# A change to a kernel

A Trainium2 kernel in raw Bass. Each change is traced through the code before it is run; then its result is given, and at the end why.

## The inputs

From the reference program:

~~~python
D_MODEL = 1024
BATCH = 1
SEQ = 512
DEPTH = 2
D_RNN = 1024
RNN_BLOCKS = 16
RNN_BLOCK = D_RNN // RNN_BLOCKS
CONV_WIDTH = 4
LRU_C = 8.0
N_HEADS = 16
QK_NOPE = 64
QK_ROPE = 32
V_HEAD = 64
Q_LORA = 384
KV_LORA = 256
ROPE_THETA = 10000.0
Q_BLOCK = 128
D_MIX = N_HEADS * V_HEAD
IN_WIDTH = 2 * D_RNN + Q_LORA + KV_LORA + QK_ROPE + 2 * D_MIX
D_FF = 3 * D_MODEL
FFN_CONV_WIDTH = 3
ALPHA = (2 * DEPTH) ** 0.25
BETA = (8 * DEPTH) ** -0.25
EPS = 1e-6
NEG_INF = -1e30
HY_WIDTH = D_MODEL // 4
HY_GROUPS = 4
ATT_WIDTH = D_MODEL // 2
ATT_HEADS = 4
ATT_HEAD_DIM = ATT_WIDTH // (2 * ATT_HEADS)
POOL_WINDOWS = (2, 4, 8, 16)
POOL_WIDTH = D_MODEL - HY_WIDTH - ATT_WIDTH
POOL_GROUP = POOL_WIDTH // len(POOL_WINDOWS)
IN_WIDTH_2 = 3 * HY_WIDTH + 3 * ATT_WIDTH + POOL_WIDTH
ROPE_THETA_2 = 500000.0
ROPE_DIM = ATT_HEAD_DIM // 4
HY_EMB = 33
HY_BANDS = (HY_EMB - 1) // 2
HY_FILTER_HIDDEN = 64
HY_DECAY_TARGET = 1e-2
HY_FAST_DECAY = 0.3
HY_SLOW_DECAY = 1.5
HY_SHIFT = 0.0
def setup_inputs(seed=0):
    out = dict(first_inputs(seed))
    for name, value in second_inputs(seed + 1).items():
        if name != "x":
            out[name + "_2"] = value
    return out
def setup_inputs(seed=0):
    import zlib
    import numpy as np
    out = dict(_drawn_inputs(seed))
    spreads = {}
    factors = {'gx_b': 8.0,
     'ga_b': 27.099,
     'q_norm_g': 8.0,
     'kv_norm_g': 8.0,
     'ffn_conv_b': 3.672,
     'hy_conv_b_2': 3.948,
     'hy_fb1_2': 6.194,
     'hy_freq1_2': 5.392,
     'hy_fb2_2': 4.656,
     'hy_freq2_2': 5.101,
     'att_lq1_2': 7.924,
     'att_lk1_2': 5.522,
     'att_lk2_2': 11.13,
     'att_subln_g_2': 3.466,
     'pool_b_2': 7.706,
     'pool_scale_2': 4.454,
     'moe_bgc_2': 7.952,
     'moe_bgf_2': 25.298,
     'ple_bg_2': 26.165,
     'att_lq2_2': 4.401}
    for name, (base, spread) in spreads.items():
        noise = np.random.default_rng([zlib.crc32(name.encode()), seed]).standard_normal(out[name].shape)
        drawn = base * np.exp(spread * noise) if base else spread * noise
        out[name] = jnp.asarray(drawn.astype(out[name].dtype))
    for name, factor in factors.items():
        out[name] = (out[name] * factor).astype(out[name].dtype)
    return out
~~~

## The kernel

This version passes the check below. Parts that the changes do not touch are left out, as marked.

~~~python
from contextlib import ExitStack
from itertools import product
import numpy as np
import concourse.bass as bass
from concourse import mybir
F32 = mybir.dt.float32
F32R = mybir.dt.float32r
I32 = mybir.dt.int32
ALU = mybir.AluOpType
ACT = mybir.ActivationFunctionType
AXX = mybir.AxisListType.X
ds = bass.ds
P = 128
S = 512
D = 1024
DEPTH = 2
HEAD = 1
C8 = D // P
# ... lines 19 to 23 left out
FC = FF // P
# ... lines 25 to 68 left out
CST, NCST = columns([("ident", P), ("mask", P), ("invf", 1), ("sign", 1)])
class Count:
    def __init__(self, sem):
        self.sem, self.n, self.off = sem, 0, 0
# ... lines 73 to 98 left out
class Shared:
    def __init__(self, nc, mem, ps):
        self.ps = ps
        self.xh = mem.at("xh", 0, [P, C8, S], F32R)
# ... lines 103 to 108 left out
        self.ones_d = mem.at("ones_d", 207.25, [P, P])
        self.eps = mem.at("eps", 207.0625, [P, 4])
        self.tk = mem.at("tk_1", 207.125, [P, 6, 4])
# ... lines 112 to 115 left out
def split_unit(g, nc, sem, sh, slot, split_slot, n, apart=None):
# ... lines 117 to 161 left out
def three(nc, out, wh, wl, xh, xl, first, last, **kw):
    nc.tensor.matmul(out, wh, xh, start=first, stop=False, **kw)
    nc.tensor.matmul(out, wh, xl, start=False, stop=False, **kw)
    return nc.tensor.matmul(out, wl, xh, start=False, stop=last, **kw)
def unit_products(pe, nc, sem, sh, xh, xl, bank, n, parity, first=True, last=True, ready=None, order=range(8), apart=None):
    pe.wait_ge(sem["w_split"], n + 1)
    wh, wl = apart or (sh.wh[:, parity, :, :], sh.wl[:, parity, :, :])
    for k in order:
        if ready is not None and k in ready:
            pe.wait_ge(sem[ready[k][0]], ready[k][1])
        mm = three(nc, bank, wh[:, k, :], wl[:, k, :], xh[:, k, :], xl[:, k, :],
                   first and k == order[0], last and k == order[-1])
    mm.then_inc(sem["unit_done"], 1)
def two_units(pe, nc, sem, sh, xh, xl, banks, n, parity, ready, order=tuple(range(C8)), at_first=1):
    def high_rows(i, k):
        pe.wait_ge(sem["xh_ready"], ready + max(i + 1, at_first))
        if i == 0 and at_first > 1:
            pe.wait_ge(sem["xa_ready"], ready + at_first)
        for j in range(2):
            u = (parity + j) % 2
            nc.tensor.matmul(banks[j], sh.wh[:, u, k, :], xh[:, k, :], start=i == 0, stop=False, skip_group_check=True)
            nc.tensor.matmul(banks[j], sh.wl[:, u, k, :], xh[:, k, :], start=False, stop=False, skip_group_check=True)
    def low_rows(i, k):
        pe.wait_ge(sem["x_ready"], ready + i + 1)
        for j in range(2):
            u = (parity + j) % 2
            mm = nc.tensor.matmul(banks[j], sh.wh[:, u, k, :], xl[:, k, :], start=False, stop=i == C8 - 1, skip_group_check=True)
            if i == C8 - 1:
                mm.then_inc(sem["unit_done"], 1)
    pe.wait_ge(sem["w_split"], n + 2)
    for i, k in enumerate(order):
        high_rows(i, k)
        if i:
            low_rows(i - 1, order[i - 1])
    low_rows(C8 - 1, order[-1])
def counts(layer, per_layer):
# ... lines 198 to 204 stand in the diff
    ps_sum7, ps_sq7 = ps[:, 2, :], ps[:, 0, :]
    delta, square, var, std, rstd, part = (tk[:, n, :] for n in range(6))
    class Tensor:
        def first_mean(self, pe):
            pe.wait_ge(sem["z_ready"], z0 + 1)
            nc.tensor.matmul(ps_shift, ones_c, z[:, 0, :], start=True, stop=True).then_inc(sem["shift_mm"], 1)
        def sums(self, pe, filling=lambda step: None):
            def token_sums(out, src):
                for j in range(4):
                    mm = nc.tensor.matmul(out[:, j:j + 1], src[:, j * P:j * P + P], ones_d[:, 0:1], start=True, stop=True)
                return mm
            def every_channel(out, src):
                for j in range(4):
                    mm = nc.tensor.matmul(out[:, j * P:j * P + P], src[:, j:j + 1].to_broadcast([P, P]), ident, start=True, stop=True)
                return mm
            pe.wait_ge(sem["za_ready"], r + 1)
            token_sums(ps_sum, za).then_inc(sem["sum_part"], 1)
            filling(0)
            pe.wait_ge(sem["z_ready"], z0 + C8)
            token_sums(ps_sum7, z[:, C8 - 1, :]).then_inc(sem["sum_mm"], 1)
            pe.wait_ge(sem["sq_acc"], (r + 1) * (C8 - 2))
            token_sums(ps_sq, sqa).then_inc(sem["sqs_part"], 1)
            pe.wait_ge(sem["sq_part"], (r + 1) * C8)
            token_sums(ps_sq7, sqb[:, (C8 - 1) % 2, :]).then_inc(sem["sqs_mm"], 1)
            filling(1)
            pe.wait_ge(sem["delta_ready"], r + 1)
            every_channel(ps_delta, delta).then_inc(sem["delta_mm"], 1)
            pe.wait_ge(sem["rstd_there"], r + 1)
            every_channel(ps_rstd, rstd).then_inc(sem["rstd_mm"], 1)
            filling(2)
    class Vector:
        def before(self, dve, do, m):
            V = nc.vector
            if of_x:
# ... lines 239 to 241 left out
            dve.wait_ge(sem["t_ready"], t0 + m + 1)
            V.scalar_tensor_tensor(z[:, m, :], xl[:, m, :], ALPHA, ps_res, ALU.mult, ALU.add).then_inc(sem["t_taken"], 1)
            dve.wait_ge(sem["t_taken"], t0 + m + 1)
            if m >= 2:
                do(V.tensor_tensor(z[:, m, :], z[:, m, :], ps_shift, ALU.subtract))
        def add(self, dve, do, m, bank):
            V = nc.vector
            if of_x and m < 2:
                V.scalar_tensor_tensor(z[:, m, :], z[:, m, :], ALPHA, bank, ALU.mult, ALU.add).then_inc(sem["z_ready"], 1)
            else:
                V.tensor_tensor(z[:, m, :], z[:, m, :], bank, ALU.add).then_inc(sem["z_ready"], 1)
            dve.wait_ge(sem["z_ready"], z0 + m + 1)
            if m == 1:
                dve.wait_ge(sem["shift_mm"], r + 1)
                for k in range(2):
                    V.tensor_tensor(z[:, k, :], z[:, k, :], ps_shift, ALU.subtract).then_inc(sem["zs_ready"], 1)
                dve.wait_ge(sem["zs_ready"], 2 * (r + 1))
                do(V.tensor_tensor(za, z[:, 0, :], z[:, 1, :], ALU.add))
            elif m == 2:
                do(V.tensor_tensor(ps_acc, za, z[:, m, :], ALU.add))
            elif m == C8 - 2:
                V.tensor_tensor(za, z[:, m, :], ps_acc, ALU.add).then_inc(sem["za_ready"], 1)
            elif 2 < m < C8 - 2:
                do(V.tensor_tensor(ps_acc, z[:, m, :], ps_acc, ALU.add))
        def normalise(self, dve, do):
            V = nc.vector
            dve.wait_ge(sem["sum_part"], r + 1)
            do(V.tensor_copy(part, ps_sum[:, 0:4]))
            dve.wait_ge(sem["sum_mm"], r + 1)
            V.tensor_tensor(delta, part, ps_sum7[:, 0:4], ALU.add).then_inc(sem["delta_ready"], 1)
            do(V.tensor_tensor(ps_sum7[:, 4:8], part, ps_sum7[:, 0:4], ALU.add))
            dve.wait_ge(sem["delta_ready"], r + 1)
            do(V.tensor_tensor(square, delta, ps_sum7[:, 4:8], ALU.mult))
            dve.wait_ge(sem["sqs_part"], r + 1)
            do(V.tensor_tensor(square, ps_sq[:, 0:4], square, ALU.subtract))
            dve.wait_ge(sem["sqs_mm"], r + 1)
            V.tensor_tensor(var, square, ps_sq7[:, 0:4], ALU.add).then_inc(sem["var_ready"], 1)
            dve.wait_ge(sem["std_there"], r + 1)
            V.reciprocal(rstd, std).then_inc(sem["rstd_there"], 1)
            dve.wait_ge(sem["delta_mm"], r + 1)
            def centre(k):
                do(V.tensor_tensor(z[:, k, :], z[:, k, :], ps_delta, ALU.subtract))
            centre(0)
            centre(1)
# ... lines 286 to 291 stand in the diff
        def residual(self, act, m):
            if m:
                act.wait_ge(sem["t_taken"], t0 + m)
            nc.scalar.activation(ps_res, xh[:, m, :], ACT.Copy, scale=ALPHA).then_inc(sem["t_ready"], 1)
        def root_there(self, act):
            nc.scalar.activation(eps_copy, eps, ACT.Sqrt).then_inc(sem["sqrt_there"], 1)
        def squares(self, act, m):
            if m < 2:
                act.wait_ge(sem["zs_ready"], 2 * r + m + 1)
            else:
                act.wait_ge(sem["z_ready"], z0 + m + 1)
                act.wait_ge(sem["sq_acc"], r * (C8 - 2) + (m - 2 if m > 2 else 1))
            nc.scalar.activation(sqb[:, m % 2, :], z[:, m, :], ACT.Square).then_inc(sem["sq_part"], 1)
        def root(self, act):
            act.wait_ge(sem["var_ready"], r + 1)
            nc.scalar.activation(std, var, ACT.Sqrt, bias=eps).then_inc(sem["std_there"], 1)
# ... lines 308 to 314 stand in the diff
            if m:
                g.wait_ge(sem["sq_part"], r * C8 + m + 1)
            if m == 1:
                nc.gpsimd.tensor_tensor(sqa, sqb[:, 0, :], sqb[:, 1, :], ALU.add).then_inc(sem["sq_acc"], 1)
            if m > 1:
                g.wait_ge(sem["sq_acc"], r * (C8 - 2) + m - 1)
                nc.gpsimd.tensor_tensor(sqa, sqa, sqb[:, m % 2, :], ALU.add).then_inc(sem["sq_acc"], 1)
        def low_parts(self, g):
            for k in range(C8):
                g.wait_ge(sem["xa_ready"], x0 + k + 1)
                nc.gpsimd.tensor_tensor(xl[:, k, :], z[:, k, :], xh[:, k, :], ALU.subtract).then_inc(sem["x_ready"], 1)
    return Tensor(), Vector(), Scalar(), Pool()
def entry_sums(nc, sem, sh, r, x0, ident, ones_d, bias, shift_b, eps, sqb, sqa, tk):
    ps, z = sh.ps, sh.z
    ps_bias, ps_sums, ps_sq, ps_sq7, ps_delta = ps[:, 7, 256:256 + C8], ps[:, 1, 0:4 * C8], ps[:, 3, 0:4], ps[:, 2, 0:4], ps[:, 4, :]
    delta, square, var, std, rstd, part = (tk[:, n, :] for n in range(6))
    class Tensor:
        def mean_bias(self, pe):
            nc.tensor.matmul(ps_bias, ones_d, bias, start=True, stop=True).then_inc(sem["bias_mm"], 1)
        def sums(self, pe):
            def token_sums(out, src):
                for j in range(4):
                    mm = nc.tensor.matmul(out[:, j:j + 1], src[:, j * P:j * P + P], ones_d[:, 0:1], start=True, stop=True)
                return mm
            for k in range(C8):
                pe.wait_ge(sem["xa_ready"], x0 + k + 1)
                mm = token_sums(ps_sums[:, 4 * k:4 * k + 4], z[:, k, :])
            mm.then_inc(sem["sum_mm"], 1)
            pe.wait_ge(sem["sq_acc"], (r + 1) * (C8 - 2))
            token_sums(ps_sq, sqa).then_inc(sem["sqs_part"], 1)
            pe.wait_ge(sem["sq_part"], (r + 1) * C8)
            token_sums(ps_sq7, sqb[:, (C8 - 1) % 2, :]).then_inc(sem["sqs_mm"], 1)
            pe.wait_ge(sem["delta_ready"], r + 1)
            for j in range(4):
                nc.tensor.matmul(ps_delta[:, j * P:j * P + P], delta[:, j:j + 1].to_broadcast([P, P]), ident, start=True, stop=True)
    class Vector:
        def shift(self, dve, do):
            V = nc.vector
            dve.wait_ge(sem["bias_mm"], 1)
            do(V.reduce_sum(part[:, 0:1], ps_bias, AXX))
            do(V.tensor_scalar(shift_b, bias, part[:, 0:1], None, ALU.subtract))
# ... lines 356 to 367 left out
    class Scalar:
        def rows(self, act, gain, zn):
            def square(k):
                act.wait_ge(sem["xa_ready"], x0 + k + 1)
                if k >= 2:
                    act.wait_ge(sem["sq_acc"], r * (C8 - 2) + (k - 2 if k > 2 else 1))
                nc.scalar.activation(sqb[:, k % 2, :], z[:, k, :], ACT.Square).then_inc(sem["sq_part"], 1)
            for k in range(C8 + 1):
                if k < C8:
                    act.wait_ge(sem["zn_ready"], zn + k + 1)
                    nc.scalar.activation(z[:, k, :], z[:, k, :], ACT.Identity, scale=gain(k), bias=shift_b[:, k:k + 1]
                                         ).then_inc(sem["xa_ready"], 1)
                if k:
                    square(k - 1)
            act.wait_ge(sem["var_ready"], r + 1)
            nc.scalar.activation(std, var, ACT.Sqrt, bias=eps).then_inc(sem["std_there"], 1)
    class Pool:
        def add_squares(self, g):
            for m in range(1, C8 - 1):
                g.wait_ge(sem["sq_part"], r * C8 + m + 1)
                if m == 1:
                    nc.gpsimd.tensor_tensor(sqa, sqb[:, 0, :], sqb[:, 1, :], ALU.add).then_inc(sem["sq_acc"], 1)
                else:
                    g.wait_ge(sem["sq_acc"], r * (C8 - 2) + m - 1)
                    nc.gpsimd.tensor_tensor(sqa, sqa, sqb[:, m % 2, :], ALU.add).then_inc(sem["sq_acc"], 1)
    return Tensor(), Vector(), Scalar(), Pool()
def entry_norm(nc, sem, sh, ident, par, g0, b0, tk):
    ps, z, xh, xl = sh.ps, sh.z, sh.xh, sh.xl
    ps_delta, ps_rstd, rstd = ps[:, 4, :], ps[:, 5, :], tk[:, 4, :]
    def tensor(pe):
        for j in range(4):
            mm = nc.tensor.matmul(ps_rstd[:, j * P:j * P + P], rstd[:, j:j + 1].to_broadcast([P, P]), ident, start=True, stop=True)
        mm.then_inc(sem["in_rstd"], 1)
    def vector(dve, do):
        V = nc.vector
        for k in range(2):
            do(V.tensor_tensor(z[:, k, :], z[:, k, :], ps_delta, ALU.subtract))
# ... lines 405 to 417 stand in the diff
            g.wait_ge(sem["xa_ready"], k + 1)
            nc.gpsimd.tensor_tensor(xl[:, k, :], z[:, k, :], xh[:, k, :], ALU.subtract).then_inc(sem["x_ready"], 1)
    return tensor, vector, scalar, pool
LN_SEMS = ["z_ready", "sqrt_there", "xa_ready", "xh_ready", "x_ready"]
SHIFT_SEMS = ["shift_mm", "zs_ready", "t_ready", "t_taken", "sq_part", "sq_acc", "za_ready", "sum_part", "sum_mm", "sqs_part", "sqs_mm", "delta_ready", "var_ready",
              "std_there", "rstd_there", "delta_mm", "rstd_mm", "zn_ready"]
STREAM_SEMS = [f"w_in{j}" for j in range(RAW)] + ["w_turn", "w_hi", "w_split", "unit_done"]
def reduce_angle(dve, nc, step, r, ang, n):
    step.step(dve, nc.vector.tensor_scalar(n, ang, 1.0 / TWO_PI, MAGIC, ALU.mult, ALU.add))
    step.step(dve, nc.vector.tensor_scalar(n, n, -MAGIC, None, ALU.add))
    step.step(dve, nc.vector.scalar_tensor_tensor(r, n, -PI2_A, ang, ALU.mult, ALU.add))
    step.step(dve, nc.vector.scalar_tensor_tensor(r, n, -PI2_B, r, ALU.mult, ALU.add))
    step.step(dve, nc.vector.scalar_tensor_tensor(r, n, -PI2_C, r, ALU.mult, ALU.add))
    step.step(dve, nc.vector.tensor_scalar(r, r, PI_DOWN, -PI_DOWN, ALU.min, ALU.max))
def first_block(nc, mem, sh, d_x, d_pos, d_cst, d_w, d_gw, d_par, d_par2):
    with ExitStack() as ctx:
        ps, xh, xl = sh.ps, sh.xh, sh.xl
        at = mem.at
        qt = at("qt", 64, [P, 2, S])
        rt = at("rt", 68, [P, 2, S])
        kt = at("kt", 72, [P, 2, 2, S])
        hid_h = at("hid_h", 80, [P, FC, S], F32R)
        hid_l = at("hid_l", 128, [P, FC, S], F32R)
        gate_r = at("gate_r", 80, [P, C8, S])
        merged_h = at("merged_h", 80, [P, C8, S], F32R)
        rnn_in = at("rnn_in", 96, [P, C8, S])
        vals = at("vals", 112, [P, 4, D])
        merged_l = at("merged_l", 128, [P, C8, S], F32R)
        lat_h = at("lat_h", 144, [P, KVC + QC, S], F32R)
        lat_l = at("lat_l", 154, [P, KVC + QC, S], F32R)
        gw = at("gw", 64, [P, PAIRS, 2, 64])
        lat_sq = at("lat_sq", 166, [P, KVC + QC, S])
        av = at("av", 128, [P, PAIRS, S])
        m2a = at("m2a", 164, [P, EARLY, S])
# ... lines 452 to 465 left out
        cst, ones_d, eps, par2, tk, apart_next = sh.cst, sh.ones_d, sh.eps, sh.par2, sh.tk, sh.apart
# ... lines 467 to 470 left out
        sqb = at("sqb", 176, [P, 2, S])
        sqa = at("sqa", 180, [P, S])
        za = at("za", 182, [P, S])
        ones_c = at("ones_c", 203.1875, [P, P])
# ... lines 475 to 477 left out
        names = (STREAM_SEMS + SHIFT_SEMS + ["z_ready", "x_ready", "xa_ready", "xh_ready", "sqrt_there",
                 "gw_in", "par_in", "cst_in", "pos_in", "first_in0", "first_in1", "first_in2", "first_in3", "first_hi0", "first_hi1",
                 "first_xh", "first_xl", "consts", "x_in0", "x_in1", "x_in2", "x_in3",
                 "lat_evac", "x_tap", "conv_ready", "lat_sq", "lat_add", "lat_mm", "lat_std", "lat_rstd", "lat_scaled", "lat_high", "lat_ready",
                 "kpe_sum", "kpe_ready", "dve_step", "ang_ready", "sin_ready", "abs_ready", "expl_ready", "lru_ready", "half_ready",
                 "gate_mm", "gate_sig", "a_ready", "th_ready", "w1_ready", "m2_ready", "mu_ready", "g_ready", "rnn_done",
                 "v_mm", "v_ready", "q_mm", "k_mm", "qn_ready", "qr_ready", "k_ready", "s_mm", "nmax_ready", "p_ready",
                 "t_mm", "pt_ready", "pn_ready", "y_mm", "y_taken", "merged", "gb_sig", "ga_sig",
                 "ff_tap", "ff_conv", "ff_gelu", "ff_done", "bias_mm"])
        sem, sem_range = sems(nc, ctx, names)
        def chunk(t, k):
            return t[:, k, :] if isinstance(k, int) else t[:, ds(k, 1), :]
        def one(t, k):
            return t[:, k:k + 1] if isinstance(k, int) else t[:, ds(k, 1)]
        def col(layer, name, k=0):
            return one(pars[layer], k + PAR1[name][0])
        SCORE_BANK, SCORE_AT = (0, 0, 1, 2), (0, P, 0, 0)
        PB_AT = (7 * P, 8 * P, 4 * P, 0)
        PT_KEYS = (0, 4 * P, 7 * P, 9 * P)
        PT_DONE = ((4, 0, 4, (0,)), (3, 4, 3, (1,)), (5, 7, 3, (2, 3)))
        ORDER = (3, 2, 0, 1)
        def gate_unit(p, which):
            base = U_ATT + PER_PAIR * p
            return base + which + (1 if p < PAIRS - 1 else 0)
        def qk_unit(p):
            return U_ATT + PER_PAIR * (p - 1) if p else U_QK0
        def g_unit(m):
            return U_G + m + (1 if m >= EARLY else 0)
        def x_bank(m):
            return (U_X + m) % 4
        def v_bank(t):
            return (t + 2) % 4
        def g_bank(m):
            return (m + 2) % 4 if m < EARLY else (4, 3)[m - EARLY]
        def m2(p):
            return m2a[:, p, :] if p < EARLY else m2b[:, p - EARLY, :]
        ident = cst[:, CST["ident"][0]:CST["ident"][0] + P]
        mask = cst[:, CST["mask"][0]:CST["mask"][0] + P]
        norms = [shifted_norm(nc, sem, sh, 2 * layer + n, (2 * layer + n) * C8, (2 * layer + n) * C8, layer * C8, ident, ones_c[:, :],
                              ones_d[:, :], eps[:, 3:4], eps[:, 2:3],
                              lambda k, layer=layer, n=n: col(layer, f"ln{n + 1}_g", k), lambda k, layer=layer, n=n: col(layer, f"ln{n + 1}_b", k),
                              sqb, sqa[:, :], za[:, :], tk, n == 1) for layer in range(DEPTH) for n in range(2)]
        ln2_b = PAR1["ln2_b"][0]
        entry = entry_sums(nc, sem, sh, 2 * DEPTH, (2 * DEPTH - 1) * C8, ident, ones_d[:, :], pars[DEPTH - 1][:, ln2_b:ln2_b + C8],
                           shift_b[:, :], eps[:, 0:1], sqb, sqa[:, :], tk)
        pos = at("pos", 196, [P, S], I32)
        with nc.Block() as block:
            @block.sync
            def _(sp):
                def load_rows(q):
                    sp.dma_start(sh.z[:, 2 * q:2 * q + 2, :], d_x[:, 2 * q:2 * q + 2, :]).then_inc(sem[f"x_in{q}"], 16)
                def load_first(j):
                    sp.dma_start(sh.ring[:, j, :], d_w[j:j + 1].rearrange("a p n -> p (a n)")).then_inc(sem[f"first_in{j}"], 16)
                load_rows(0)
                sp.wait_ge(sem["x_in0"], 16)
                load_rows(1)
                load_first(1)
                sp.wait_ge(sem["x_in1"], 16)
                load_rows(2)
                load_rows(3)
                sp.wait_ge(sem["x_in2"], 16)
                load_first(2)
                sp.dma_start(cst[:, :], d_cst).then_inc(sem["cst_in"], 16)
                sp.dma_start(pos[:, :], d_pos).then_inc(sem["pos_in"], 16)
                load_first(3)
                for layer in range(DEPTH):
                    sp.dma_start(pars[layer][:, :], d_par[layer:layer + 1].rearrange("a p n -> p (a n)")).then_inc(sem["par_in"], 16)
                for layer in range(DEPTH):
                    at = counts(layer, PER1)
                    gates_from = U_X // 2
                    if layer:
                        stream_units(sp, sem, sh.ring, d_w, 0, layer * U1, layer * U1 + gates_from)
                        sp.wait_ge(sem["x_ready"], at("x_ready", 0))
                    else:
                        sp.wait_ge(sem["first_xl"], C8)
                    sp.dma_start(gw[:, :, :, :], d_gw[layer * PAIRS:layer * PAIRS + PAIRS].rearrange("a p (k m) -> p a k m", m=64)
                                 ).then_inc(sem["gw_in"], 16)
                    stream_units(sp, sem, sh.ring, d_w, 0, layer * U1 + (gates_from if layer else 0), layer * U1 + U_DOWN + 3 * DOWN_PER)
                    if layer == DEPTH - 1:
# ... lines 557 to 563 left out
            def _(g):
                nc.gpsimd.memset(ones_d[:, :], 1.0 / D).then_inc(sem["consts"], 1)
                nc.gpsimd.memset(ones_c[:, :], 1.0 / P).then_inc(sem["consts"], 1)
                nc.gpsimd.memset(eps[:, 3:4], EPS1).then_inc(sem["consts"], 1)
                nc.gpsimd.memset(eps[:, 0:1], LN_EPS).then_inc(sem["consts"], 1)
                nc.gpsimd.memset(eps[:, 1:2], 1e-6).then_inc(sem["consts"], 1)
# ... lines 570 to 606 left out
            def _(pe):
                pe.sem_inc(sem["unit_done"], SPLIT)
                for layer in range(DEPTH):
                    at = counts(layer, PER1)
                    def unit(bank, n, parity, xh=sh.xh, xl=sh.xl, **kw):
                        unit_products(pe, nc, sem, sh, xh, xl, bank, at("w_split", n), parity, **kw)
                    if layer:
                        two_units(pe, nc, sem, sh, xh, xl, (ps[:, 0, :], ps[:, 1, :]), layer * U1, 0, at("x_ready", -C8))
# ... lines 615 to 621 left out
                    def latent_sums():
                        for n, k in enumerate((0, KVC)):
                            pe.wait_ge(sem["lat_add"], at("lat_add", n + 1))
                            nc.tensor.matmul(ps[:, 4 + n, :], ones_d[:, :], lat_sq[:, k, :], start=True, stop=True
# ... lines 626 to 680 left out
                    def half_gate(bank, n, half):
                        if half == 0:
                            pe.wait_ge(sem["w_split"], at("w_split", n + 1))
                        for k in range(4 * half, 4 * half + 4):
                            mm = three(nc, bank, sh.wh[:, n % 2, k, :], sh.wl[:, n % 2, k, :], xh[:, k, :], xl[:, k, :],
# ... lines 686 to 698 left out
                    def turn(h):
# ... lines 700 to 704 left out
                        for bank, first, _, keys in PT_DONE:
                            if bank == 5 and h >= 2 and h % 2 == 0:
                                pe.wait_ge(sem["y_taken"], at("y_taken", h // 2))
                            for j in keys:
                                for b in range(j, 4):
                                    to = PT_KEYS[j] - first * P + (b - j) * P
                                    mm = nc.tensor.transpose(ps[:, bank, to:to + P], pb[:, h % 2, PB_AT[b] + j * P:PB_AT[b] + j * P + P], ident)
# ... lines 712 to 796 left out
                    two_units(pe, nc, sem, sh, xh, xl, (ps[:, 0, :], ps[:, 1, :]), at("w_split", U_UP), U_UP % 2, at("x_ready", 0))
# ... lines 798 to 820 left out
            def _(act):
# ... lines 822 to 824 left out
                for k in range(C8):
                    act.wait_ge(sem[f"x_in{k // 2}"], 16)
                    nc.scalar.activation(xh[:, k, :], sh.z[:, k, :], ACT.Copy).then_inc(sem["first_xh"], 1)
# ... lines 828 to 830 left out
                for layer in range(DEPTH):
                    at = counts(layer, PER1)
                    act.wait_ge(sem["abs_ready"], at("abs_ready", 1))
                    nc.scalar.activation(lru[:, 1, :], lru[:, 0, :], ACT.Exp, scale=-1.0).then_inc(sem["expl_ready"], 1)
# ... lines 835 to 844 left out
                    def rnn_gates(p):
# ... lines 846 to 851 left out
                        nc.scalar.activation(tx[upper, i, :], ps[upper, 6, :], ACT.Tanh, scale=0.5, bias=x_bias[upper, :])
                        act.wait_ge(sem["gate_mm"], at("gate_mm", 2 * p + 2))
                        nc.scalar.activation(tx[lower, i, :], ps[lower, 7, :], ACT.Tanh, scale=0.5, bias=x_bias[lower, :]
# ... lines 855 to 857 left out
                        nc.scalar.activation(ta[upper, i, :], ps[lower, 6, :], ACT.Tanh, scale=0.5, bias=a_bias[lower, :])
                        nc.scalar.activation(ta[lower, i, :], ps[upper, 7, :], ACT.Tanh, scale=0.5, bias=a_bias[upper, :]
                                             ).then_inc(sem["gate_sig"], 1)
                        act.wait_ge(sem["gate_sig"], at("gate_sig", 2 * p + 2))
                        nc.scalar.activation(av[:, p, :], ta[:, i, :], ACT.Exp, scale=lru[:, 5, p:p + 1], bias=lru[:, 5, p:p + 1]
                                             ).then_inc(sem["a_ready"], 1)
                        act.wait_ge(sem["a_ready"], at("a_ready", 2 * p + 1))
                        nc.scalar.activation(ta[:, i, :], ta[:, i, :], ACT.Tanh, scale=lru[:, 4, p:p + 1], bias=lru[:, 4, p:p + 1]
                                             ).then_inc(sem["th_ready"], 1)
                        nc.scalar.activation(m2(p), av[:, p, :], ACT.Square).then_inc(sem["a_ready"], 1)
                    for m in range(C8):
                        act.wait_ge(sem["unit_done"], at("unit_done", SPLIT + U_X + m + 1))
                        nc.scalar.activation(rnn_in[:, m, :], ps[:, x_bank(m), :], ACT.Identity, scale=col(layer, "conv_w", 3 * C8 + m),
                                             bias=col(layer, "conv_b", m)).then_inc(sem["x_tap"], 1)
                        if m == 0:
                            for n, (bank, width) in enumerate(((4, KVC * P), (5, QC * P))):
                                act.wait_ge(sem["lat_mm"], at("lat_mm", n + 1))
                                nc.scalar.activation(stat[:, n, :], ps[:, bank, :], ACT.Sqrt, scale=float(D) / width,
                                                     bias=eps[:, 3:4]).then_inc(sem["lat_std"], 1)
# ... lines 877 to 897 left out
                    def evac_q(h, bank):
# ... lines 899 to 902 left out
                        nc.scalar.activation(qt[0:64, h % 2, :], ps[0:64, bank, :], ACT.Copy, scale=SCALE1).then_inc(sem["qn_ready"], 1)
# ... lines 904 to 907 left out
                    def expo(h):
                        for i, b in enumerate(ORDER):
                            act.wait_ge(sem["nmax_ready"], at("nmax_ready", 4 * h + (i + 1 if i < 2 else 4)))
                            n, c = (b + 1) * P, h % 4 * 4 + b
                            nc.scalar.activation(pb[:, h % 2, PB_AT[b]:PB_AT[b] + n], ps[:, SCORE_BANK[b], SCORE_AT[b]:SCORE_AT[b] + n],
                                                 ACT.Exp, bias=small[:, 1, c:c + 1], accum_out=small[:, 2, c:c + 1]
# ... lines 914 to 931 left out
                    for p in range(PAIRS):
# ... lines 933 to 943 left out
                        nc.scalar.activation(tb[:, :], ps[:, 6, :], ACT.Tanh, scale=0.5).then_inc(sem["gb_sig"], 1)
                        evac_pt(h + 1)
                        act.wait_ge(sem["unit_done"], at("unit_done", SPLIT + gate_unit(p, 1) + 1))
                        nc.scalar.activation(tga[:, :], ps[:, 7, :], ACT.Tanh, scale=0.5).then_inc(sem["ga_sig"], 1)
# ... lines 948 to 957 left out
                    with act.Fori(0, FC // 4) as i:
                        for j in range(4):
                            f = i * 4 + j
                            act.wait_ge(sem["ff_done"], at("ff_done", HEAD + (f - 1 if j else f)))
                            for half in range(2):
                                act.wait_ge(sem["unit_done"], at("unit_done", SPLIT + f * 2 + (U_UP + half + 1)))
                                nc.scalar.activation(taps[:, j % 2, half, :], ps[:, 2 * j + half, :], ACT.Identity,
                                                     scale=col(layer, "ffw", f + (2 * 2 * FC + half * FC)),
                                                     bias=col(layer, "ffb", f + half * FC)).then_inc(sem["ff_tap"], 1)
# ... lines 967 to 979 left out
            def _(dve):
# ... lines 981 to 986 left out
                for k in range(C8):
                    dve.wait_ge(sem["first_xh"], k + 1)
                    nc.vector.tensor_tensor(xl[:, k, :], sh.z[:, k, :], xh[:, k, :], ALU.subtract).then_inc(sem["first_xl"], 1)
# ... lines 990 to 1003 left out
                for layer in range(DEPTH):
                    at = counts(layer, PER1)
                    V = nc.vector
                    par = pars[layer]
# ... lines 1008 to 1011 left out
                    lam = par[:, PAR1["lam"][0]:PAR1["lam"][0] + C8]
# ... lines 1013 to 1015 left out
                    g0 = PAR1["gx_b"][0]
                    V.tensor_scalar(half_b[:, :], par[:, g0:g0 + 2 * C8], 0.5, None, ALU.mult).then_inc(sem["half_ready"], 1)
# ... lines 1018 to 1180 left out
                    def residual(norm, u0, per_tile, shift=None):
                        for m in range(C8):
                            if shift is not None and m == 4:
                                shift(dve, do)
# ... lines 1185 to 1210 left out
                    residual(norms[2 * layer + 1][1], U_DOWN, DOWN_PER, entry[1].shift if layer == DEPTH - 1 else None)
# ... lines 1212 to 1244 left out
PAR2, NPAR2 = columns([("hw", 9 * HYC), ("hb", 3 * HYC), ("fb1", 1), ("fr1", 1), ("fb2", 1), ("fr2", 1),
                       ("bias", HYC), ("lq1", 1), ("lq2", 1), ("lk1", 1), ("lk2", 1), ("lam0", 1), ("lam1", 1),
# ... lines 1247 to 1249 left out
CST2, NCST2 = columns([("ident", P), ("out_g", C8), ("out_b", C8)])
# ... lines 1251 to 1259 left out
PER2 = {"w_split": U2, "unit_done": U2, "z_ready": C8, "x_ready": 2 * C8, "xa_ready": 2 * C8, "xh_ready": 2 * C8, "par_in2": 16, "tab_in": 32,
# ... lines 1261 to 1277 left out
def second_block(nc, mem, sh, sems_before, d_cst, d_tab, d_w, first_unit, d_par, d_p, d_pw, d_rt, d_eu, d_ed, xrows, yrows, out):
    with ExitStack() as ctx:
        ps, z, xh, xl = sh.ps, sh.z, sh.xh, sh.xl
# ... lines 1281 to 1322 left out
        apart, par, ones_d, eps, tk1 = sh.apart, sh.par2, sh.ones_d, sh.eps, sh.tk
# ... lines 1324 to 1340 left out
        tk = at_("tk", 192, [P, 5, 4])
# ... lines 1342 to 1359 left out
        ones_c = at_("ones_c2", 206.25, [P, P])
        sqb = at_("sqb2", 148, [P, 2, S])
        sqa = at_("sqa2", 152, [P, S])
        za = at_("za2", 154, [P, S])
        names = (STREAM_SEMS + LN_SEMS + SHIFT_SEMS + ["par_in2", "cst_in2", "tab_in", "trig_in", "p_in", "proj_evac2", "cos_done", "ot_taken", "hy_tap",
# ... lines 1365 to 1373 left out
                 "tk_mean", "tk_sq", "tk_std", "tk_rstd", "tk_norm", "tk_last", "xt_mm", "pg_sig", "pp_done", "pt_hi", "pt_lo", "pq_mm", "pq_evac", "stored", "in_rstd", "in_rows", "consts"])
        sem, sem_range = sems(nc, ctx, names)
        def chunk(t, k):
            return t[:, k, :] if isinstance(k, int) else t[:, ds(k, 1), :]
        def col(name, k=0, n=1, rows=P):
            at_ = PAR2[name][0] + k
            return par[0:rows, at_:at_ + n]
# ... lines 1381 to 1383 left out
        ident = con("ident")
# ... lines 1385 to 1406 left out
        entry = entry_norm(nc, sem, sh, sh.cst[:, 0:P], par, PAR2["in_g"][0], PAR2["in_b"][0], tk1)
        norms = [shifted_norm(nc, sem, sh, layer, (1 + layer) * C8, (1 + 2 * layer) * C8, layer * C8, ident, ones_c[:, :], ones_d[:, :],
                              eps[:, 0:1], eps[:, 2:3], lambda k: col("ln1_g", k), lambda k: col("ln1_b", k),
                              sqb, sqa[:, :], za[:, :], tk1, False) for layer in range(DEPTH)]
        nc.all_engine_barrier(sems_to_clear=range(min(sem_range.start, sems_before.start), max(sem_range.stop, sems_before.stop)))
        with nc.Block() as block:
            @block.sync
            def _(sp):
                for layer in range(DEPTH):
# ... lines 1416 to 1453 left out
                    if layer + 1 < DEPTH:
                        sp.dma_start(par[:, :], d_par[layer + 1:layer + 2].rearrange("a p n -> p (a n)")).then_inc(sem["par_in2"], 16)
# ... lines 1456 to 1472 left out
            def _(g):
# ... lines 1474 to 1477 left out
                nc.gpsimd.memset(ones_c[:, :], 1.0 / P).then_inc(sem["consts"], 1)
                for layer in range(DEPTH):
# ... lines 1480 to 1585 left out
                    for c in range(3):
                        g.wait_ge(sem["tk_rstd"], at("tk_rstd", c + 1))
                        nc.gpsimd.tensor_scalar(yg[:, 2 * c, :], yg[:, 2 * c, :], tk[:, 1, c:c + 1], tk[:, 4, c:c + 1], ALU.add, ALU.mult
                                                ).then_inc(sem["tk_norm"], 1)
                    if layer + 1 < DEPTH:
                        for i, k in enumerate(LAST_FIRST):
                            g.wait_ge(sem["xa_ready"], at("xa_ready", 2 * C8 + i // 2 * 2 + 2))
                            g.wait_ge(sem["xh_ready"], at("xh_ready", 2 * C8 + i + 1))
                            nc.gpsimd.tensor_tensor(xl[:, k, :], z[:, k, :], xh[:, k, :], ALU.subtract).then_inc(sem["x_ready"], 1)
# ... lines 1595 to 1601 left out
            def _(pe):
                pe.sem_inc(sem["unit_done"], SPLIT)
                for layer in range(DEPTH):
                    at = counts(layer, PER2)
                    T = nc.tensor
                    def unit(bank, n, parity, rh=xh, rl=xl, **kw):
# ... lines 1608 to 1612 left out
                    two_units(pe, nc, sem, sh, xh, xl, (ps[:, 6, :], ps[:, 7, :]), at("w_split", V_POOL), 0, at("x_ready", 0),
# ... lines 1614 to 1642 left out
                    for q in range(AC):
# ... lines 1644 to 1647 left out
                        for kk, t in [(kk, t) for t in range(4) for kk in range(2)] if q == 0 else product(range(2), range(4)):
# ... lines 1649 to 1651 left out
                            mm = three(nc, ps[:, t, :], xh[:, k, tok], xl[:, k, tok], flat(sh.wh, n, kk), flat(sh.wl, n, kk),
# ... lines 1653 to 1662 left out
                    def hyena_half(j, half):
# ... lines 1664 to 1667 left out
                        for k in range(4 * half, 4 * half + 4):
                            mm = three(nc, ps[:, 6 + j % 2, :], sh.wh[:, n % 2, k, :], sh.wl[:, n % 2, k, :], xh[:, k, :], xl[:, k, :],
# ... lines 1670 to 1672 left out
                    def values_out():
                        pe.wait_ge(sem["hy_v"], at("hy_v", HYC))
                        for c in range(HYC):
                            for t in range(4):
                                mm = T.transpose(ps[:, 6 + c, t * P:t * P + P], hy[:, 4 + c, tokens(t)], ident)
# ... lines 1678 to 1721 left out
                    def turn(n):
# ... lines 1723 to 1729 left out
                        for j in range(4):
                            mm = T.transpose(ps[:, 4, j * P:j * P + P], pexp[:, n % 2, 0, j * P:j * P + P], ident)
# ... lines 1732 to 1741 left out
                    def turn_out(h):
                        pe.wait_ge(sem["o_nrm"], at("o_nrm", h + 1))
                        pe.wait_ge(sem["at_ready"], at("at_ready", 4 * AHEADS if h == AHEADS - 1 else 4 * h + 7))
                        for b in range(4):
                            mm = T.transpose(ps[:, 4, b * P:b * P + P], osb[:, h % 2, b, :], ident)
# ... lines 1747 to 1837 left out
                    two_units(pe, nc, sem, sh, xh, xl, (ps[:, 0, :], ps[:, 1, :]), at("w_split", V_PLEG), V_PLEG % 2, at("x_ready", C8))
                    pe.wait_ge(sem["router_ready"], at("router_ready", 1))
                    pe.wait_ge(sem["xa_ready"], at("xa_ready", 2 * C8))
# ... lines 1841 to 1844 left out
                    def rows_out(n):
# ... lines 1846 to 1848 left out
                        for k in range(4):
                            mm = T.transpose(ps[:, 4 + half, k * P:k * P + P], z[:, half * 4 + k, t * P:t * P + P], ident)
# ... lines 1851 to 1880 left out
                    def turn_rows(j):
# ... lines 1882 to 1886 left out
                        for k in range(C8):
                            mm = T.transpose(ps[:, turn_bank(j) + k // 4, k % 4 * P:k % 4 * P + P], xg[:, j % 2, k * P:k * P + P], ident)
# ... lines 1889 to 1913 left out
                    def turn_hidden(j):
                        pe.wait_ge(sem["hact"], at("hact", j + 1))
                        for f in range(EC):
                            mm = T.transpose(ps[:, 4, f * P:f * P + P], hact[:, f * P:f * P + P], ident)
# ... lines 1918 to 1944 left out
                    for c in range(4):
# ... lines 1946 to 1949 left out
                        for k in range(C8):
                            mm = T.transpose(ps[:, 2 * c + k // 4, k % 4 * P:k % 4 * P + P], z[:, k, c * P:c * P + P], ident)
                        mm.then_inc(sem["zt_mm"], 1)
                    pe.wait_ge(sem["zt_taken"], at("zt_taken", 4))
                    for c in range(4):
# ... lines 1955 to 1958 left out
                        for i, k in enumerate(LAST_FIRST):
                            mm = T.transpose(ps[:, k, c * P:c * P + P], yg[:, 2 * c, k * P:k * P + P], ident)
# ... lines 1961 to 1963 left out
            def _(act):
                for layer in range(DEPTH):
# ... lines 1966 to 1974 left out
                    def hy_tile(j):
                        u = HY_ORDER[j]
                        act.wait_ge(sem["unit_done"], at("unit_done", SPLIT + hy_unit(j) + 1))
                        A(hy[:, u, :], ps[:, 6 + j % 2, :], ACT.Identity, scale=col("hw", 3 * HYC + u), bias=col("hb", u)
# ... lines 1979 to 1986 left out
                    for n in range(2 * AC):
                        act.wait_ge(sem["unit_done"], at("unit_done", SPLIT + V_QK + n + 1))
                        A(qk[:, n, :], ps[:, n % 4, :], ACT.Copy, scale=0.125 if n < AC else 1.0).then_inc(sem["proj_evac2"], 1)
# ... lines 1990 to 2019 left out
                    def expo(n):
# ... lines 2021 to 2023 left out
                        for c in range(2):
                            A(pexp[:, n % 2, c, :], ps[:, 2 * (n % 2) + c, :], ACT.Exp,
                              bias=small[:, n % 2, 2 + c:3 + c], accum_out=small[:, n % 2, 4 + c:5 + c]
# ... lines 2027 to 2032 left out
                    def head_out(n):
# ... lines 2034 to 2038 left out
                        A(osb[:, h % 2, b, :], ps[:, 5, 0:P], ACT.Copy, scale=r).then_inc(sem["o_sc"], 1)
                        unread = hid[:, 0, 0:P] if n > NORM_AT[-1] else spec[:, 0, 0:P]
                        A(unread, ps[:, 5, 0:P], ACT.Square, scale=r, accum_out=headv[:, h % 2, b:b + 1]
                          ).then_inc(sem["o_sq"], 1)
                        if b == 3:
                            act.wait_ge(sem["o_sq"], at("o_sq", n + 1))
                            A(headv[:, h % 2, 4:8], headv[:, h % 2, 0:4], ACT.Sqrt, scale=1.0 / P, bias=eps[:, 0:1]
                              ).then_inc(sem["o_std"], 1)
                        if n == 3:
                            act.wait_ge(sem["norm_mm"], at("norm_mm", 1))
                            A(lamt[:, 6:8], ps[:, 5, P:P + 2], ACT.Sqrt, bias=eps[:, 1:2]).then_inc(sem["norm_std"], 1)
# ... lines 2050 to 2076 left out
                    for m in range(C8):
# ... lines 2078 to 2080 left out
                        if m == 2:
                            act.wait_ge(sem["p_in"], at("p_in", 32))
                            A(early_ph[:, :, :], early_p[:, :, :], ACT.Copy, scale=0.5).then_inc(sem["pt_hi"], 1)
# ... lines 2084 to 2093 left out
                    A(pT_h[:, :, :], pT[:, :, :], ACT.Copy, scale=0.5).then_inc(sem["pt_hi"], 1)
# ... lines 2095 to 2104 left out
                    for m in range(C8):
# ... lines 2106 to 2109 left out
                        A(to, ps[:, m % 4, :], ACT.Tanh, scale=0.5, bias=half_b[:, m:m + 1]).then_inc(sem["pg_sig"], 1)
# ... lines 2111 to 2159 left out
                    A(eps[:, 2:3], eps[:, 0:1], ACT.Sqrt)
                    for c in range(4):
                        act.wait_ge(sem["tk_mean"], at("tk_mean", c + 1))
                        A(yg[:, 2 * c + 1, :], yg[:, 2 * c, :], ACT.Square, bias=tk[:, 1, c:c + 1], accum_out=tk[:, 2, c:c + 1]
                          ).then_inc(sem["tk_sq"], 1)
                        act.wait_ge(sem["tk_sq"], at("tk_sq", c + 1))
                        A(tk[:, 3, c:c + 1], tk[:, 2, c:c + 1], ACT.Sqrt, scale=1.0 / D, bias=eps[:, 0:1]).then_inc(sem["tk_std"], 1)
                    if layer + 1 < DEPTH:
                        act.wait_ge(sem["par_in2"], at("par_in2", 32))
                    for i, k in enumerate(LAST_FIRST):
                        if i % 4 == 0:
                            act.wait_ge(sem["xt_mm"], at("xt_mm", 7 + i // 4))
                        if layer + 1 < DEPTH:
                            g_, b_ = col("in_g", k), col("in_b", k)
                            if i % 2:
                                act.wait_ge(sem["xa_ready"], at("xa_ready", 2 * C8 + i))
                            A(xh[:, k, :], ps[:, k, :], ACT.Identity, scale=g_, bias=b_).then_inc(sem["xh_ready"], 1)
                        elif i % 2 == 0:
                            g_, b_ = con("out_g", k, 1), con("out_b", k, 1)
                            A(z[:, k, :], ps[:, k, :], ACT.Identity, scale=g_, bias=b_).then_inc(sem["xa_ready"], 1)
            @block.vector
            def _(dve):
                step = Count(sem["dve_step2"])
                dve.sem_inc(sem["z_ready"], C8)
                for layer in range(DEPTH):
# ... lines 2185 to 2333 left out
                    def hyena_out():
                        dve.wait_ge(sem["att_done"], at("att_done", AHEADS - 1))
                        dve.wait_ge(sem["unit_done"], at("unit_done", SPLIT + V_OUT))
                        for c in range(HYC):
                            do(V.tensor_scalar(tmp[:, c, :], hy[:, 4 + c, :], col("bias", c), None, ALU.mult))
# ... lines 2339 to 2387 left out
                    do(V.tensor_tensor(fold[:, :], ident[:, 0:20], ident[:, 32:52], ALU.add))
                    for g in (64, 96):
                        do(V.tensor_tensor(fold[:, :], fold[:, :], ident[:, g:g + 20], ALU.add))
# ... lines 2391 to 2456 left out
                    E = EXPERTS
# ... lines 2458 to 2477 left out
                    more, upto, shift = rsc[:, 3, 0:E], rsc[:, 3, E:2 * E], rsc[:, 3, 2 * E:3 * E]
# ... lines 2479 to 2482 left out
                    do(V.tensor_tensor(shift, upto, more, ALU.subtract))
                    do(V.scalar_tensor_tensor(shift, shift, float(P), con_rt("over"), ALU.mult, ALU.add))
                    rank = ps[:, 7, P:P + 4 * E].rearrange("p (t e) -> p t e", e=E)
                    where, far = by_expert(4), by_expert(5)
                    do(V.scalar_tensor_tensor(far, rank, float(P), shift.unsqueeze(1).to_broadcast([P, 4, E]), ALU.is_ge, ALU.mult))
# ... lines 2488 to 2577 left out
                    def pick_rows(c):
                        dve.wait_ge(sem["zt_mm"], at("zt_mm", c + 1))
                        dve.wait_ge(sem[f"yg_in{c}"], at(f"yg_in{c}", 16))
                        V.scalar_tensor_tensor(yg[:, 2 * c, :], yg[:, 2 * c, :], 1.0, ps[:, 2 * c:2 * c + 2, :].rearrange("p a b -> p (a b)"),
                                               ALU.mult, ALU.add, accum_out=tk[:, 0, c:c + 1]).then_inc(sem["zt_taken"], 1)
                        dve.wait_ge(sem["zt_taken"], at("zt_taken", c + 1))
                        V.tensor_scalar(tk[:, 1, c:c + 1], tk[:, 0, c:c + 1], -1.0 / D, None, ALU.mult).then_inc(sem["tk_mean"], 1)
                    def row_norm(c):
                        dve.wait_ge(sem["tk_std"], at("tk_std", c + 1))
                        V.reciprocal(tk[:, 4, c:c + 1], tk[:, 3, c:c + 1]).then_inc(sem["tk_rstd"], 1)
                        if c == 3:
                            dve.wait_ge(sem["tk_rstd"], at("tk_rstd", 4))
                            V.tensor_scalar(yg[:, 2 * c, :], yg[:, 2 * c, :], tk[:, 1, c:c + 1], tk[:, 4, c:c + 1], ALU.add, ALU.mult
# ... lines 2591 to 2598 left out
                    for i, k in enumerate(LAST_FIRST):
                        if i % 4 == (0 if layer + 1 < DEPTH else 1):
                            dve.wait_ge(sem["xt_mm"], at("xt_mm", 7 + i // 4))
                        if layer + 1 < DEPTH:
                            k = LAST_FIRST[i ^ 1]
                            if i % 2:
                                dve.wait_ge(sem["xh_ready"], at("xh_ready", 2 * C8 + i))
                            V.tensor_scalar(z[:, k, :], ps[:, k, :], col("in_g", k), col("in_b", k), ALU.mult, ALU.add
                                            ).then_inc(sem["xa_ready"], 1)
# ... lines 2608 to 2614 left out
        sh = Shared(nc, mem, ps)
# ... lines 2616 to 2631 left out
def _first_layout(a):
    out = {}
    w1, gw, par = [], [], []
    for l in range(DEPTH):
# ... lines 2636 to 2664 left out
        par.append(np.concatenate([own[n] if n in own else _cols(a[n][l]) for n in (
# ... lines 2666 to 2669 left out
    out["par1"] = np.stack(par)
# ... lines 2671 to 2686 left out
def _tables():
# ... lines 2688 to 2694 left out
    cst["ident"] = np.eye(P)
# ... lines 2696 to 2707 left out
    za = (wp[:, None] * bands[None, :]).astype(np.float64)
    cst["z"] = _rows(np.concatenate([tt[:, None], np.cos(za), -np.sin(za)], 1).T)
# ... lines 2710 to 2718 left out
def _second_layout(a):
# ... lines 2720 to 2724 left out
    w2, par, ple, expert_up, expert_down = [], [], [], [], []
    for l in range(DEPTH):
# ... lines 2727 to 2748 left out
        parts = {
# ... lines 2750 to 2752 left out
            "bias": _cols(a["hy_bias_2"][l]),
# ... lines 2754 to 2765 left out
        par.append(np.concatenate([parts[n] for n in PAR2], 1))
# ... lines 2767 to 2775 left out
    out["par2"] = np.stack(par)
# ... lines 2777 to 2796 left out
~~~

## The check

Each version is built for the chip and then run in the instruction-level simulator with its race detector on. The run must end, and the outputs must be finite and agree with the reference within bounds. A version can fail by a data race, a semaphore race, a deadlock, NaN or inf, wrong values, a read of memory that it has not written, or a refusal by the build. The simulator fills memory that was never written with NaN and refuses most reads of bytes that still belong to an earlier tile. The race detector takes semaphore waits and drains, with what follows from them, as order. Queue order serves between TensorE's matmuls and transposes, except in the row-tile case below; on another engine it does not order a compute instruction's write after an earlier compute instruction's read, whatever the distance. It also counts as data races, when nothing orders them, two engines on one PSUM bank and 32-partition quadrant, reads included; two matmuls from different row tiles of one tiling mode into one bank and quadrant; and two Pool instructions in which different Q7 cores both read or both write the same 16 partitions, the cores being counted from each operand's start partition. A wait on an engine's compute instruction covers its earlier compute instructions. Most reads of SBUF or PSUM bytes last written under another tensor's name are refused, padding included.

## Change 1, to the kernel above

~~~diff
--- before.py
+++ after.py
@@ -198,7 +198,7 @@
     def at(name, value):
         return value + layer * per_layer[name]
     return at
-def shifted_norm(nc, sem, sh, r, z0, x0, t0, ident, ones_c, ones_d, eps, eps_copy, gain, shift, sqb, sqa, za, tk, of_x):
+def shifted_norm(nc, sem, sh, r, z0, x0, t0, ident, ones_c, ones_d, eps, eps_copy, gain, shift, sqb, sqa, za, tk, of_x, own_first=True):
     ps, z, xh, xl = sh.ps, sh.z, sh.xh, sh.xl
     ps_shift, ps_res, ps_acc, ps_sum, ps_sq = ps[:, 4, :], ps[:, 5, :], ps[:, 6, :], ps[:, 7, :], ps[:, 4, :]
     ps_delta, ps_rstd = ps[:, 5, :], ps[:, 6, :]
@@ -286,6 +286,9 @@
             dve.wait_ge(sem["rstd_mm"], r + 1)
             for k in range(C8):
                 V.tensor_tensor(z[:, k, :], z[:, k, :], ps_rstd, ALU.mult).then_inc(sem["zn_ready"], 1)
+                if k == 0 and own_first:
+                    dve.wait_ge(sem["zn_ready"], r * C8 + 1)
+                    V.tensor_scalar(xh[:, 0, :], z[:, 0, :], gain(0), shift(0), ALU.mult, ALU.add).then_inc(sem["xh_ready"], 1)
                 if k + 2 < C8:
                     centre(k + 2)
     class Scalar:
@@ -308,7 +311,10 @@
         def normalise(self, act):
             for k in range(C8):
                 act.wait_ge(sem["zn_ready"], r * C8 + k + 1)
-                nc.scalar.activation(xh[:, k, :], z[:, k, :], ACT.Identity, scale=gain(k), bias=shift(k)).then_inc(sem["xh_ready"], 1)
+                if k == 0 and own_first:
+                    act.wait_ge(sem["xh_ready"], x0 + 1)
+                else:
+                    nc.scalar.activation(xh[:, k, :], z[:, k, :], ACT.Identity, scale=gain(k), bias=shift(k)).then_inc(sem["xh_ready"], 1)
                 nc.scalar.activation(z[:, k, :], z[:, k, :], ACT.Identity, scale=gain(k), bias=shift(k)).then_inc(sem["xa_ready"], 1)
     class Pool:
         def add_squares(self, g, m):
@@ -405,13 +411,19 @@
         dve.wait_ge(sem["in_rstd"], 1)
         for k in range(C8):
             V.tensor_tensor(z[:, k, :], z[:, k, :], ps_rstd, ALU.mult).then_inc(sem["in_rows"], 1)
+            if k == 0:
+                dve.wait_ge(sem["in_rows"], 1)
+                V.tensor_scalar(xh[:, 0, :], z[:, 0, :], par[:, g0:g0 + 1], par[:, b0:b0 + 1], ALU.mult, ALU.add).then_inc(sem["xh_ready"], 1)
             if k + 2 < C8:
                 do(V.tensor_tensor(z[:, k + 2, :], z[:, k + 2, :], ps_delta, ALU.subtract))
     def scalar(act):
         for k in range(C8):
             act.wait_ge(sem["in_rows"], k + 1)
             g, b = par[:, g0 + k:g0 + k + 1], par[:, b0 + k:b0 + k + 1]
-            nc.scalar.activation(xh[:, k, :], z[:, k, :], ACT.Identity, scale=g, bias=b).then_inc(sem["xh_ready"], 1)
+            if k == 0:
+                act.wait_ge(sem["xh_ready"], 1)
+            else:
+                nc.scalar.activation(xh[:, k, :], z[:, k, :], ACT.Identity, scale=g, bias=b).then_inc(sem["xh_ready"], 1)
             nc.scalar.activation(z[:, k, :], z[:, k, :], ACT.Identity, scale=g, bias=b).then_inc(sem["xa_ready"], 1)
     def pool(g):
         for k in range(C8):
~~~

### Trace

1. The diff in order.
   - `shifted_norm` gains `own_first=True`.
   - `Vector.normalise`: after the multiply of row 0, DVE waits `zn_ready` at `r * C8 + 1`, writes `xh[:, 0, :]` from `z[:, 0, :]`, and increments `xh_ready`.
   - `Scalar.normalise`: at k = 0 the ACT write of `xh` becomes `act.wait_ge(sem["xh_ready"], x0 + 1)`; the in-place write of `z` stays.
   - `entry_norm.vector`: the same DVE write at k = 0, after `in_rows` reaches 1.
   - `entry_norm.scalar`: the ACT write at k = 0 becomes a wait for `xh_ready` at 1.
   - No PSUM bank, pool tag or address changes. The two printed lists of `shifted_norm` calls are not in the diff.

2. New operands. `V.tensor_scalar(xh[:, 0, :], z[:, 0, :], gain(0), shift(0), ALU.mult, ALU.add)` has one [128, 512] SBUF input, two [P, 1] scalars of one parameter table and an F32R SBUF output. The Trainium skill's VectorE page allows [P, 1] scalars of one dtype and computes in fp32. DVE already does the same mult/add with two column scalars in the `LAST_FIRST` loop. The formula equals ACT's `scale * in + bias`. This is legal.

3. Same-engine hazard on DVE. The skill's VectorE page warns that consecutive DVE instructions do not make a read after a write safe. Here the multiply increments `zn_ready` from `r*8` to `r*8+1`, and `dve.wait_ge(sem["zn_ready"], r * C8 + 1)` stands before the read. For r = 0, 1, 3 the values are 1, 9, 25. The next DVE multiply, k = 1, is issued after that wait, so no other increment can meet it. `centre(2)` touches row 2 only. This closes.

4. Who meets `xh_ready` at `x0 + 1` in the ordinary pair of `Vector.normalise` and `Scalar.normalise`? With x0 = 8: the previous norm ends at 8; DVE makes 9; ACT waits for 9 and only then issues its k = 1 write, making 10; the last, k = 7, makes 16. The total is still eight, one by DVE and seven by ACT. ACT cannot supply the ninth itself, since its increments follow its wait. In `second_block`, x0 is 8 and 24, and the `LAST_FIRST` rows take 16 to 24 on ACT. The count agrees.

5. Is there a deadlock? DVE's new instruction waits only on DVE's own multiply. ACT then waits on DVE. Nothing in that pair waits on ACT's row 0. For r = 0: `zn_ready` 1, DVE writes `xh`, `xh_ready` 1, ACT scales `z`, `xa_ready` 1. No cycle.

6. Readers of `xh[:, 0, :]`. `high_rows(0, 0)` waits `xh_ready` at `ready + 1`, now DVE's increment, which is the producing instruction. `low_parts` waits `xa_ready` at `x0 + 1`; that ACT write comes after ACT's wait for `xh_ready`, so DVE's write is ordered before Pool's read by transitivity. Earlier readers: `residual` reads `xh` and increments `t_ready`, for which DVE waits in `before`; PE's earlier reads precede the units whose banks DVE adds. The exact unit waits in the left-out residual body are not printed, but an add reads a finished bank. No open reader appears in this pairing.

7. Does ACT overwrite `z[:, 0, :]` while DVE still reads it for `xh`? In `Scalar.normalise` the wait `xh_ready >= x0 + 1` precedes the in-place activation, so the DVE read has completed. In `entry_norm.scalar` the wait for 1 does the same: `in_rows` 1, DVE read and write, `xh_ready` 1, ACT in place. k = 1 and k = 7 use ACT for both writes, in the old order with unchanged reads. Both pairings close.

8. For `Vector.normalise`, the protection in step 7 lives only in `Scalar.normalise`. Is every `Vector.normalise` paired with it? The norm list in `first_block` builds four norms, r = 0 to 3, ending `sqb, sqa[:, :], za[:, :], tk, n == 1)`, so `own_first` is True for all, including r = 3. For the last norm, `first_block` also builds `entry_sums` with r = 4 and x0 = 24. Its `Scalar.rows` is the ACT side that consumes normalised rows:
   `act.wait_ge(sem["zn_ready"], zn + k + 1)` then `nc.scalar.activation(z[:, k, :], z[:, k, :], ACT.Identity, scale=gain(k), bias=shift_b[:, k:k + 1]).then_inc(sem["xa_ready"], 1)`.
   It increments `xa_ready` from x0 = 24, the same counts that the r = 3 norm's `Scalar.normalise` would use, so it replaces that method for the last norm. It waits on `zn_ready`, which is incremented in the printed code only by `shifted_norm`'s `Vector.normalise`; `residual(norms[2 * layer + 1][1], ...)` is called for the last layer too. The call sites of `normalise` and `rows` are left out, but the semaphores tie them.

9. That case by hand, with zn = 24. DVE multiplies row 0 and raises `zn_ready` to 25. Two instructions are then released:
   - DVE: `V.tensor_scalar(xh[:, 0, :], z[:, 0, :], ...)`, reading all 512 columns of `z` row 0 on 128 partitions.
   - ACT: the `rows` activation for k = 0, writing the same bytes of `z` in place.
   ACT's only wait before this write is `zn_ready >= 25`, met before the DVE read starts. `rows` holds no wait on `xh_ready`, and DVE holds none on `xa_ready`. A read on one engine and a write on another have no order. Before the change DVE did not read row 0 after `zn_ready`, so this access is new.

10. Could anything else order them? For k = 1, ACT waits `zn_ready` at 26, which follows the DVE `xh` instruction, but the row-0 write comes earlier. Row 0's `square` comes later still. The race stays open.

11. Would the values suffer? The `xh` row written for r = 3 is rewritten by `entry_norm` in the second block after the barrier, and `z` itself is not altered by the DVE read. The outputs would probably agree, and the extra `xh_ready` increment is followed by the barrier and clear. So the race detector is what reports the fault.

12. Forecast: the ordinary norms and `entry_norm` are closed by the `xh_ready` waits. The last norm of the first block keeps the new DVE read while its ACT partner `rows` lacks that wait, so a data race on `z[:, 0, :]` is expected on every schedule.

Verdict before the run: it fails with a data race (chance of passing: 6 in 100).

### Result

The version failed with a data race.

~~~text
RaceCondition: Single-core race (core 0)
WRITE(z_54) without proper synchronization with prior op READ(z_54) which is DVE instruction #1330, but this WRITE is only synchronized with DVE instructions through #1329.
Prior Instruction I-11812 : DVE TensorScalarPtr wait:S[zn_ready]>=25 out=[dt.float32r@xh_49_set:[[4096, 128], [1, 512]]] in=[dt.float32@z_54_set:[[4096, 128], [1, 512]], dt.float32@par_1_92_set+85:[[293, 128], [1, 1]], dt.float32@par_1_92_set+93:[[293, 128], [1, 1]]] op0=AluOpType.mult reverse0=False op1=AluOpType.add reverse1=False apply_transpose=False is_tensor_scalar_addr=False is_scalar_tensor_tensor=False is_tensor_tensor_scan=False negate_second_output=False  update:S[xh_ready]++1
Current Instruction I-9200 : ACT Activation wait:S[zn_ready]>=25 out=[dt.float32@z_54_set:[[4096, 128], [1, 512]]] in=[dt.float32@z_54_set:[[4096, 128], [1, 512]], dt.float32@shift_b_96_set:[[8, 128], [1, 1]], dt.float32@par_1_92_set+85:[[293, 128], [1, 1]], 0] func=ActivationFunctionType.Identity  update:S[xa_ready]++1
~~~

## Trying a fix

Steps 8 and 9 found it: the prior READ, DVE I-11812, and the current WRITE, ACT I-9200 with `shift_b`, both wait only for `zn_ready` at 25. The last norm, ending in `entry_sums`, must receive `own_first=False`; its `xh` row is rewritten by `entry_norm`.

~~~diff
--- before.py
+++ after.py
@@ -529,5 +529,5 @@
                               ones_d[:, :], eps[:, 3:4], eps[:, 2:3],
                               lambda k, layer=layer, n=n: col(layer, f"ln{n + 1}_g", k), lambda k, layer=layer, n=n: col(layer, f"ln{n + 1}_b", k),
-                              sqb, sqa[:, :], za[:, :], tk, n == 1) for layer in range(DEPTH) for n in range(2)]
+                              sqb, sqa[:, :], za[:, :], tk, n == 1, 2 * layer + n < 2 * DEPTH - 1) for layer in range(DEPTH) for n in range(2)]
         ln2_b = PAR1["ln2_b"][0]
         entry = entry_sums(nc, sem, sh, 2 * DEPTH, (2 * DEPTH - 1) * C8, ident, ones_d[:, :], pars[DEPTH - 1][:, ln2_b:ln2_b + C8],
~~~

Only r = 3 loses the DVE read and its `xh_ready` increment, returning that norm to the passing order. The norms r = 0, 1, 2, both second-block norms and `entry_norm` keep the DVE row and the matching ACT wait, with eight increments each. The remaining risk is an unprinted reader or parameter load that was ordered against ACT's old write but is not ordered against DVE's new one. Chance of passing: 90 in 100.

The patched version passed the check.

The run confirms that with `own_first` false for r = 3 no race is reported, and that the unprinted readers and parameter loads named in the forecast raise none for the rows DVE still writes. The patch cures the fault. It drops the DVE row for that one norm alone. There `rows` writes no `xh` row that DVE could take over, and nothing printed reads that row before `entry_norm` rewrites it; no other printed place needs mending. The patched version was not run on a chip.

## Why change 1 failed

The rule is the check's: a read on one engine and a later write of the same bytes on another need a semaphore wait or a drain, with what follows from them, between them. Before the change, DVE's last access to `z` row 0 in the norm was the multiply that raises `zn_ready`, so the wait in `rows` covered it.

On a chip the engines are unordered too, but the printed code suggests no wrong output: DVE only reads `z`, and the spoilt `xh` row is rewritten by `entry_norm` before the `xh_ready` wait admits readers, after a barrier that clears semaphores. Likely only the checker objects (not run).

The trace in hindsight. The forecast was right. Step 8 decided it by asking which ACT method partners the r = 3 norm, and step 9 gave the exact pair and count. Step 8 tied `rows` to the last norm by semaphore counts while the call sites are left out; `shift_b` in the message settles that. Step 6 rested partly on left-out residual waits, and the patched version, which keeps those `xh` writes for r = 0, 1 and 2, settles it for the checker. Step 11's claim that the outputs would probably agree was not tested.

To carry over. When a helper shared by several instances gains a read or a write whose protecting wait sits in a partner method on another engine, check that every instance has that partner, or some other wait or drain that gives the order.
